# A change to a kernel

A Trainium2 kernel in raw Bass. Each change is traced through the code before it is run; then its result is given, and at the end why.

## The inputs

From the reference program:

~~~python
D_MODEL = 2048
BATCH = 1
SEQ = 256
DEPTH = 2
N_MIXERS = 2
N_LAYERS_A = (DEPTH + 1) // 2
N_LAYERS_B = DEPTH // 2
DSA_PATTERNS = ((128, 1), (512, 4), (2048, 16))
DSA_GROUPS = len(DSA_PATTERNS)
DSA_HEADS = 16
DSA_HEAD_DIM = 128
DSA_WIDTH = DSA_HEADS * DSA_HEAD_DIM
DSA_BLOCK = 128
DSA_IN = 3 * DSA_GROUPS * DSA_WIDTH + DSA_WIDTH
MLA_HEADS = 16
MLA_Q_RANK = 512
MLA_KV_RANK = 512
MLA_NOPE = 128
MLA_ROPE = 64
MLA_V = 128
MLA_WIDTH = MLA_HEADS * MLA_V
MLA_IN = MLA_Q_RANK + MLA_KV_RANK + MLA_ROPE + MLA_WIDTH
MLA_QBLOCK = 128
ROPE_THETA = 10000.0
RMS_EPS = 1e-6
LN_EPS = 1e-5
DEEPNORM_ALPHA = (2 * DEPTH) ** 0.25
DEEPNORM_BETA = (8 * DEPTH) ** -0.25
CHUNK = 64
EPS = 1e-6
NEG = -1e30
CONV_K = 4
HD_A = 128
W_A = D_MODEL // 2
H_A = W_A // HD_A
LOOKBACK = 8
BAND = (LOOKBACK + 1) * CHUNK
REL_MAX = 256
H_B = 4
W_B = D_MODEL // 2
HD_B = W_B // H_B
FORGET_BIAS = 3.0
W_C = D_MODEL // 2
N_BLK_C = 8
BLK_C = W_C // N_BLK_C
C_RG = 8.0
HD_D = 128
def setup_inputs(seed=0):
    out = dict(first_inputs(seed))
    for name, value in second_inputs(seed + 1).items():
        if name != "x":
            out[name + "_2"] = value
    return out
def setup_inputs(seed=0):
    import zlib
    import numpy as np
    out = dict(_drawn_inputs(seed))
    spreads = {}
    factors = {'mla_q_norm': 8.0,
     'mla_kv_norm': 8.0,
     'ev_qn_gain_2': 8.0,
     'ev_kn_gain_2': 8.0,
     'ev_rel_bias_2': 4.734,
     'od_conv_c_b_2': 4.293,
     'od_gate_b_2': 6.961,
     'od_onorm_2': 3.558}
    for name, (base, spread) in spreads.items():
        noise = np.random.default_rng([zlib.crc32(name.encode()), seed]).standard_normal(out[name].shape)
        drawn = base * np.exp(spread * noise) if base else spread * noise
        out[name] = jnp.asarray(drawn.astype(out[name].dtype))
    for name, factor in factors.items():
        out[name] = (out[name] * factor).astype(out[name].dtype)
    return out
~~~

## The kernel

This version passes the check below. Parts that the changes do not touch are left out, as marked.

~~~python
from contextlib import ExitStack
import math
import numpy as np
import concourse.bass as bass
import concourse.mybir as mybir
F32 = mybir.dt.float32
F32R = mybir.dt.float32r
I32 = mybir.dt.int32
ALU = mybir.AluOpType
ACT = mybir.ActivationFunctionType
AX = mybir.AxisListType
P = 128
D = 2048
S = 256
TB = S // P
KT = D // P
N = 512
# ... lines 18 to 26 left out
AHEAD = 3
# ... lines 28 to 34 left out
class Marks:
    def __init__(self, sem, names):
        self.sem, self.n, self.names = sem, 0, []
        for name in names.split():
            name, _, k = name.partition("*")
# ... lines 40 to 42 left out
    def up(self, name):
        assert self.names[self.n % len(self.names)] == name, (name, self.names[self.n % len(self.names)])
        self.n += 1
        return self.sem, 1
    def at(self, turn, name):
        return self.sem, turn * len(self.names) + self.place[name] + 1
    def all(self, turns):
        return self.sem, turns * len(self.names)
def run(side):
    for _ in side:
        pass
def turns(n):
    for _ in range(n):
# ... lines 56 to 100 left out
    for _ in side:
        for _ in range(n):
# ... lines 103 to 112 left out
def build_program(nc, a, out, layers=(0, 1, 2, 3)):
    assert tuple(layers) == (0, 1, 2, 3)
    ctx = ExitStack()
    with ctx:
# ... lines 117 to 120 left out
        def sem(name):
            return ctx.enter_context(nc.semaphore(name))
        raw = sb("raw", [P, 4, 4, N])
        whi = sb("whi", [P, 4, 2, N], F32R)
        wlo = sb("wlo", [P, 4, 2, N], F32R)
# ... lines 126 to 142 left out
        ps = ctx.enter_context(nc.psum_tensor("ps", [P, 8, N], F32))
        class Carve:
            def __init__(self, at=0):
                self.at = at
            def __call__(self, *shape):
# ... lines 148 to 151 left out
                if len(shape) > 1:
                    names = "abcd"[:len(shape)]
                    ap = ap.rearrange(f"p ({' '.join(names)}) -> p {' '.join(names)}", **dict(zip(names, shape)))
# ... lines 155 to 163 stand in the diff
            [sem("gw_in"), sem("alog_in"), sem("dtb_in"), sem("onorm_in")]
        const = marks("const", "zero ident ones nhalf")
        setup_d = marks("setup_d", "zero vec")
        setup_p = marks("setup_p", "vec")
        rope_d = marks("rope_d", "pos ang*2 k0 k1 r*3 lim rc gt sub end")
        rope_a, rope_p = marks("rope_a", "raw tab"), marks("rope_p", "tab")
        m0_g = marks("m0_g", "iota zero first0 first1 band0 band1 same1 same2")
        m0_d = marks("m0_d", "bits0 low0 high0 bits1 low1 high1")
        xt_p, xt_a, xt_d = marks("xt_p", "t"), marks("xt_a", "hi"), marks("xt_d", "lo")
        yt_p, yt_a, yt_d = marks("yt_p", "t"), marks("yt_a", "hi"), marks("yt_d", "lo")
# ... lines 174 to 190 left out
        ct_p, ct_a, ct_d = marks("ct_p", "t"), marks("ct_a", "hi"), marks("ct_d", "lo")
        e1_a = marks("e1_a", "out*4")
        p1_d, p1_g = marks("p1_d", "t r"), marks("p1_g", "cos")
        c2_d = marks("c2_d", "gq copy bias0 bias1")
        c2_g = marks("c2_g", "zero low high ones sel one")
        e2_a, e2_d = marks("e2_a", "q v tanh"), marks("e2_d", "gate")
        p2_a, p2_g, p2_p = marks("p2_a", "v sq copy*2"), marks("p2_g", "pow"), marks("p2_p", "turn*2")
# ... lines 198 to 307 left out
        class L3:
# ... lines 309 to 314 left out
            sp, sp1, sp2, tmp8, hgb = c(8), c(8), c(8), c(8), c(16)
# ... lines 316 to 342 left out
        places, at = {}, 0
        for name, _, n in rows:
# ... lines 345 to 349 left out
        GAINS = {2: "ev", 3: "od"}
        tokens = [slice(tb * P, (tb + 1) * P) for tb in range(TB)]
        def head_scales(h):
# ... lines 353 to 359 stand in the diff
            return n, [(lambda r, s=s: r[:, 2 * s:2 * s + 2, 0:n],
                        w[2 * pairs[2 * j + s] * P:2 * (pairs[2 * j + s] + 1) * P, c0:c0 + n]
                        .rearrange("(t p) n -> p t n", p=P)) for s in range(2)]
# ... lines 363 to 366 left out
        def by_block(w, c0, j):
            return N, [(lambda r, s=s: block_half(r[:, 2 * s:2 * s + 2]),
                        w[(8 * j + 4 * s) * P:(8 * j + 4 * s + 4) * P, c0:c0 + HALF].rearrange("(t p) n -> p t n", p=P))
# ... lines 370 to 375 stand in the diff
                            w[:, 2 * p * n + c:2 * p * n + c + m].rearrange("(t p) c -> p t c", p=P)) for o, c, m in places]
        def all_rows(w, c0, n):
            return n, [(lambda r, s=s: whole_half(r[:, 2 * s:2 * s + 2], n),
# ... lines 379 to 383 left out
        def few_high(h, n):
            return flat(whi[:, h % 4])[:, 0:16 * low_at(n)].rearrange("p (t n) -> p t n", t=8)[:, :, 0:n]
        def few_low(h, n):
            return flat(whi[:, h % 4])[:, 0:16 * low_at(n)].rearrange("p (t n) -> p t n", t=8)[:, :, low_at(n):low_at(n) + n]
        def few_both(h, n):
            return flat(whi[:, h % 4])[:, 0:16 * low_at(n)].rearrange("p (t n) -> p t n", t=8)[:, :, 0:low_at(n) + n]
# ... lines 390 to 413 left out
        def weights():
            for pair in range(8):
                cols = [pair * HALF + (3 * g + t) * D for g, t in L0.BLOCKS]
                for c in cols[0:6]:
                    yield from (by_block(L0.w, c, j) for j in range(2))
                for n in (6, 8):
                    yield from (by_columns(L0.w, cols[n:n + 2], j) for j in range(4))
            yield from last_weights(L0.w_out, 0)
            yield from (by_rows(L1.w, 0, N, j) for j in range(4))
            yield all_rows(L1.w, 1024, 64)
            for c0 in (512, *(1088 + N * s for s in range(4))):
                yield from (by_rows(L1.w, c0, N, j) for j in range(4))
            for quad in range(4):
                for p in range(2):
                    yield by_heads(L1.wq, 2 * quad + p, L1.QH)
                    yield by_heads(L1.wkv, 2 * quad + p, L1.KH)
            yield from last_weights(L1.w_out, 1)
            for pair in range(4):
                for t in (0, 2):
                    cols = [pair * HALF + t * L2.W, pair * HALF + (t + 1) * L2.W]
                    yield from (by_columns(L2.w, cols, j) for j in range(4))
                    if pair + t == 0:
                        yield all_rows(L2.w, 9 * L2.W, 8)
            for s in range(2):
                yield from (by_rows(L2.w, 8 * L2.W + s * N, N, j) for j in range(4))
            for head in range(4):
                for t in (4, 6):
                    cols = [head * HALF + t * L2.W, head * HALF + (t + 1) * L2.W]
                    yield from (by_columns(L2.w, cols, j) for j in range(4))
            yield from last_weights(L2.w_out, 2)
            yield all_rows(L3.w, 6 * L3.W, 16)
            for c0 in (0, N):
                yield from (by_rows(L3.w, c0, N, j) for j in range(4))
            for half in range(2):
                for pair in (2 * half, 2 * half + 1):
                    cols = [pair * HALF + 2 * L3.W, pair * HALF + 3 * L3.W]
                    yield from (by_columns(L3.w, cols, j) for j in range(4))
                    if pair == 2 * half:
                        yield from (by_rows(L3.w, 4 * L3.W + half * N, N, j) for j in range(4))
            for c0 in (L3.W, L3.W + N, 5 * L3.W, 5 * L3.W + N):
                yield from (by_rows(L3.w, c0, N, j) for j in range(4))
            yield from last_weights(L3.w_out, 3)
        nothing = iter(())
        widths = [n for n, _ in weights()]
        loaded = [0] * 4
# ... lines 459 to 471 stand in the diff
                if u >= 4:
                    sp.wait_ge(lo_done, 2 * (u - 4) + 2)
                for dst, src in halves:
                    sp.dma_start(dst(raw[:, u % 4]), src).then_inc(raw_in[u % 4], 16)
                if u == 3:
                    sp.dma_start(small[:, 8:8 + TB].bitcast(I32), a["positions"][0].rearrange("(p t) -> p t", t=TB),
                                 allow_slow_non_contiguous=True).then_inc(tab_in[0], 16)
                    sp.dma_start(L0.inv, row(a["inv_freq"], 96)).then_inc(tab_in[1], 16)
                if u == 8:
                    sp.wait_ge(*setup_d.at(0, "zero"))
                    for name, src, n in rows:
                        g, o = places[name] // P, places[name] % P
                        sp.dma_start(vrows[o:o + n, g, :], src).then_inc(vec_in, 16)
                if u in ROWS_AT:
                    q = ROWS_AT.index(u)
                    sp.wait_ge(*xt_p.at(7, "t"))
                    sp.dma_start(x[:, :, q * N:(q + 1) * N],
                                 a["x"][0].rearrange("(t p) d -> p t d", p=P)[:, :, q * N:(q + 1) * N]).then_inc(rows_in[q], 16)
            out_rows = out[0].rearrange("(t p) d -> p t d", p=P)
            for q in range(3):
                sp.wait_ge(*add_d.at(3, f"add{q}"))
                sp.dma_start(out_rows[:, :, q * N:(q + 1) * N], x[:, :, q * N:(q + 1) * N]).then_inc(x_out[q], 16)
            for tb in range(TB):
                sp.wait_ge(*add_d.at(3, f"add{3 + tb}"))
                sp.dma_start(out_rows[:, tb, 3 * N:D], x[:, tb, 3 * N:D]).then_inc(x_out[3 + tb], 16)
            for n in range(5):
                sp.wait_ge(x_out[n], 16)
        def tensor(pe):
            half = [0]
            def unit(side, k0, n, bank, start, stop, fine=False, then=None):
                for s in range(2):
                    h = half[0]
                    pe.wait_ge(lo_done, h + 1)
                    for l in range(2):
                        k = k0 + 2 * s + l
                        hi, lo = whi[:, h % 4, l, 0:n], wlo[:, h % 4, l, 0:n]
                        for tb in range(TB):
                            o = ps[:, bank + tb, 0:n]
                            pe.matmul(o, xh[:, k, tokens[tb]], hi, start=start and s + l == 0, stop=False)
                            pe.matmul(o, xh[:, k, tokens[tb]], lo, start=False, stop=False)
                            m = pe.matmul(o, xl[:, k, tokens[tb]], hi, start=False, stop=stop and s + l == 2)
                            if l == 1 and tb == TB - 1:
                                m.then_inc(half_done, 1)
# ... lines 515 to 519 left out
                    if s == 1 and then is not None:
                        then()
                    if not fine:
                        next(side, None)
            def block_by_rows(side, bank, wait_x):
# ... lines 525 to 535 stand in the diff
                                if k:
                                    pe.matmul(ps[:, bank + c, 0:S], lo[:, t, cols], xh[:, k, :], start=False, stop=False)
# ... lines 538 to 545 stand in the diff
                        half[0] += 1
                        next(side, None)
            def few_columns(side, n, bank, layer=None, between=None):
                for s in range(2):
                    h = half[0]
                    pe.wait_ge(lo_done, h + 1)
                    both_, hi = few_both(h, n), few_high(h, n)
                    for t in range(8):
                        k = 8 * s + t
                        if layer is not None and k % 2 == 0:
                            pe.wait_ge(*xt_d.at(8 * layer + k // 2, "lo"))
# ... lines 557 to 561 left out
                        if t == 7:
                            m.then_inc(half_done, 1)
# ... lines 564 to 566 left out
                    if s == 0 and between is not None:
# ... lines 568 to 571 left out
            def four(bank, src):
                for i in range(4):
                    m = pe.transpose(ps[:, bank, i * P:(i + 1) * P], src(i // 2, i % 2), ident[:, :])
                return m
            def keep_warm(n, bank):
                for _ in range(n):
# ... lines 578 to 584 stand in the diff
                    four(4 + g % 4, lambda l, tb: x[:, tb, (2 * g + l) * P:(2 * g + l + 1) * P]).then_inc(*xt_p.up("t"))
            def first_slab(layer):
                keep_warm(14, 7)
                turn_x(layer, (0,))
                keep_warm(6, 7)
                for g in range(8):
                    h = half[0]
                    pe.wait_ge(*xt_d.at(8 * layer + g, "lo"))
                    pe.wait_ge(lo_done, h + 1)
                    for l in range(2):
                        k = 2 * g + l
                        hi, lo = whi[:, h % 4, l], wlo[:, h % 4, l]
                        for tb in range(TB):
                            o = ps[:, tb, :]
                            pe.matmul(o, xh[:, k, tokens[tb]], hi, start=k == 0, stop=False)
                            pe.matmul(o, xh[:, k, tokens[tb]], lo, start=False, stop=False)
                            m = pe.matmul(o, xl[:, k, tokens[tb]], hi, start=False, stop=k == KT - 1)
                        if k == 0:
                            turn_x(layer, (1,))
                    m.then_inc(half_done, 1)
                    half[0] += 1
                    if g < 6:
                        turn_x(layer, (g + 2,))
            def turning_x(layer):
                def then(j):
                    return (lambda: turn_x(layer, (2 * j, 2 * j + 1))) if j < 3 else None
# ... lines 611 to 617 left out
            def turning_y(layer, ready):
                def then(j):
                    def turn():
                        for i in (2 * j, 2 * j + 1):
                            if i < EARLY[layer]:
                                if i >= 2:
                                    pe.wait_ge(*yt_d.at(8 * layer + i - 2, "lo"))
# ... lines 625 to 627 left out
            def last_unit(k0, bank):
                for tb in range(TB):
                    for s in range(2):
                        h = half[0] + s
                        pe.wait_ge(lo_done, h + 1)
                        for l in range(2):
                            k = k0 + 2 * s + l
                            hi, lo = whi[:, h % 4, l], wlo[:, h % 4, l]
# ... lines 636 to 639 left out
                        if tb:
                            m.then_inc(half_done, 1)
# ... lines 642 to 644 left out
            def last_product(layer, side, free, rest, ended, fine=False):
# ... lines 646 to 652 left out
                pe.wait_ge(*yt_d.at(8 * layer + EARLY[layer] - 1, "lo"))
                for u, (s, m) in enumerate(LAST_UNITS):
                    if u < 3 or u == 6:
                        pe.wait_ge(*yt_d.at(8 * layer + 2 * m + 1, "lo"))
# ... lines 657 to 681 left out
            def tables():
# ... lines 683 to 687 left out
                pe.wait_ge(*rope_a.at(0, "raw"))
# ... lines 689 to 695 left out
            def heads0(pair):
                yield
                for hh in range(2):
                    def scores():
                        for tb in range(TB):
                            for g in range(3):
                                q, k = L0.qk[:, 2 * g, hh, tokens[tb]], L0.qk[:, 2 * g + 1, hh, tokens[tb] if g else slice(0, S)]
                                o = slice((1 + g) * P, (2 + g) * P) if g else slice(0, S)
# ... lines 704 to 715 left out
                    if hh == 0:
                        pe.wait_ge(*p0_d.at(pair, "r5"))
                    yield from attend(2 * pair + hh, scores, turned, pv, 3, hh == 1)
# ... lines 719 to 728 stand in the diff
                    if s >= 2:
                        pe.wait_ge(*s0_d.at(pair, f"sum{s - 2}"))
                    elif pair:
# ... lines 732 to 738 left out
            last_product(0, heads0(7), [yt_d.at(5, "lo"), e0_a.all(8)], [], [hd_d.at(15, "fin")])
            def norms():
                pe.wait_ge(*rope_a.at(0, "raw"))
# ... lines 742 to 746 left out
            def unit_of_heads(side, kind):
                for s in range(2):
                    h = half[0]
                    pe.wait_ge(lo_done, h + 1)
                    for l in range(2):
                        k = 4 * kind + 2 * s + l
                        first, last = s + l == 0, s + l == 2
                        for g in range(2 if kind else 3):
                            o = ps[:, 2 * kind + g // 2, g % 2 * S:(g % 2 + 1) * S]
                            hi, lo = whi[:, h % 4, l, g * P:(g + 1) * P], wlo[:, h % 4, l, g * P:(g + 1) * P]
                            pe.matmul(o, hi, xh[:, k, :], start=first and g != 1, stop=False)
                            pe.matmul(o, lo, xh[:, k, :], start=False, stop=False)
                            m = pe.matmul(o, hi, xl[:, k, :], start=False, stop=last and g != 0)
                        if kind:
                            hi, lo = whi[:, h % 4, l, S:N], wlo[:, h % 4, l, S:N]
                            for tb in range(TB):
                                o = ps[:, 3, tb * S:(tb + 1) * S]
                                pe.matmul(o, xh[:, k, tokens[tb]], hi, start=first and tb == 0, stop=False)
                                pe.matmul(o, xh[:, k, tokens[tb]], lo, start=False, stop=False)
                                m = pe.matmul(o, xl[:, k, tokens[tb]], hi, start=False, stop=last and tb == 1)
                        if l == 1:
                            m.then_inc(half_done, 1)
# ... lines 769 to 801 left out
            def turning_c(s):
                def turn():
                    pe.wait_ge(*la_d.at(0, "norm"))
                    pe.wait_ge(*la_a.at(0, "rows"))
                    for g in range(2):
                        if s:
                            pe.wait_ge(*ct_d.at(g, "lo"))
                        four(4 + g, lambda l, tb: L1.cc[:, s, tb, (2 * g + l) * P:(2 * g + l + 1) * P]).then_inc(*ct_p.up("t"))
                return turn if s < 2 else None
            def early_y():
                yield from turns(3)
                for i in range(4):
                    if i:
                        pe.wait_ge(*yt_d.at(8 + i - 1, "lo"))
# ... lines 816 to 823 left out
            for quad in range(4):
# ... lines 825 to 831 left out
                for p in range(2):
                    for kind in range(2):
                        if p or quad:
                            pe.wait_ge(*e1_a.at(quad - 1 + p, f"out{2 * (1 - p) + kind}"))
                        else:
                            pe.wait_ge(*g1_a.at(2 + kind, "tanh"))
                            pe.wait_ge(*ct_d.at(1 + 2 * kind, "lo"))
# ... lines 839 to 869 left out
            def gate_vectors():
# ... lines 871 to 875 left out
                for name, src, o in (("rli", L2.li, 0), ("rlf", L2.lf, S)):
                    pe.transpose(ps[0:4, 7, o:o + P], src[:, 0], ident[:, :])
                    pe.transpose(ps[0:4, 7, o + P:o + S], src[:, 1], ident[:, :]).then_inc(*mg_p.up(name))
                yield from turns(5)
                pe.wait_ge(*mg_d.at(0, "e"))
                for name, src, o in (("acol", L2.ra, 0), ("ecol", L2.rb, 8)):
                    pe.transpose(ps[:, 7, o:o + 4], src[0:4, 0:P], ident[0:4, 0:4])
                    pe.transpose(ps[:, 7, o + 4:o + 8], src[0:4, P:S], ident[0:4, 0:4]).then_inc(*mg_p.up(name))
# ... lines 884 to 1067 left out
            pe.wait_ge(*xt_d.at(8 * 3 + 4, "lo"))
            few_columns(nothing, 16, Q, 3, between=lambda: turn_x(3, (6, 7)))
# ... lines 1070 to 1073 left out
                pe.wait_ge(*free[n])
                project(side, N, 2 * (n % 2), fine=True,
                        then=turning_y(3, [[z3_d.at(2, "z")], [], [], [], [z3_d.at(2, "mul")], []]) if n == 11 else None)
            last_product(3, side, [yt_d.at(29, "lo"), z3_d.at(3, "z")], [], [z3_d.at(3, "mul")], fine=True)
# ... lines 1078 to 1092 stand in the diff
            def unit_of_heads(side, then):
                next(side, None)
                split(half[0] + AHEAD)
                half[0] += 1
                next(side, None)
                split(half[0] + AHEAD)
# ... lines 1099 to 1102 left out
            def unit(side, fine=False, then=None):
                for s in range(2):
                    for step in range(3 if fine else 1):
                        if step == (1 if fine else 0):
                            split(half[0] + AHEAD)
# ... lines 1108 to 1111 left out
                    if s == 1 and then is not None:
# ... lines 1113 to 1115 left out
            def few_columns(side, between=None):
                for s in range(2):
                    split(half[0] + AHEAD)
                    for _ in range(4):
                        next(side, None)
                    half[0] += 1
                    if s == 0 and between is not None:
# ... lines 1123 to 1126 left out
            def turn_x(layer, groups=range(8)):
                for g in groups:
                    act.wait_ge(*xt_p.at(8 * layer + g, "t"))
                    if layer < 2:
                        m = act.copy(xh[:, 2 * g:2 * g + 2, :], ps[:, 4 + g % 4, :].rearrange("p (l t) -> p l t", l=2))
                    else:
                        for l in range(2):
                            k = 2 * g + l
                            m = act.activation(xh[:, k, :], ps[:, 4 + g % 4, l * S:(l + 1) * S], ACT.Copy,
                                               scale=vcol(GAINS[layer], 1, k))
                    m.then_inc(*xt_a.up("hi"))
# ... lines 1138 to 1141 left out
            def turn_y(layer, i):
                place, bank = y_place(layer, i)
                act.wait_ge(*yt_p.at(8 * layer + i, "t"))
                act.copy(in_order(layer, xh, place), turned_back(layer, bank)).then_inc(*yt_a.up("hi"))
# ... lines 1146 to 1183 left out
            def attend(h, parts, scale, pt, tbank, gap, last):
# ... lines 1185 to 1193 left out
                act.copy(pt, tbank).then_inc(*hd_a.up("pt"))
# ... lines 1195 to 1197 left out
            def gate(turn, src, c, scratch, half_scale=None):
                if half_scale is None:
                    act.activation(y[:, :, c], src, ACT.Copy, scale=0.5).then_inc(*g1_a.up("half"))
                    if turn:
                        act.wait_ge(*g1_d.at(turn - 1, "gate"))
                    act.activation(scratch, src, ACT.Tanh, scale=0.5).then_inc(*g1_a.up("tanh"))
# ... lines 1204 to 1224 left out
            def table_rows(tb):
                if tb == 0:
                    act.wait_ge(*rope_d.at(0, "end"))
                for hf in range(2):
                    sg = 1.0 if hf == 0 else -1.0
                    o = slice(hf * 64, hf * 64 + 64)
                    act.activation(L0.cosr[:, tb, o], L0.rc[:, tb, 0:64], ACT.Sin)
                    act.activation(L0.sinr[:, tb, o], L0.r[:, tb, 0:64], ACT.Sin, scale=sg)
                    o = slice(hf * 32, hf * 32 + 32)
                    act.activation(cosb[:, tb, o], L0.rc[:, tb, 64:96], ACT.Sin)
                    m = act.activation(sinb[:, tb, o], L0.r[:, tb, 64:96], ACT.Sin, scale=sg)
                if tb == 1:
                    m.then_inc(*rope_a.up("raw"))
            def tables():
# ... lines 1239 to 1244 left out
                act.copy(L0.cosa, ps[:, 6, 0:S])
                act.copy(L0.sina, ps[:, 6, S:N]).then_inc(*rope_a.up("tab"))
# ... lines 1247 to 1249 left out
            def heads0(pair):
# ... lines 1251 to 1253 left out
                for g in range(3):
                    m = act.copy(L0.vb[:, g], L0.h[:, 6 + g])
# ... lines 1256 to 1261 left out
                    yield from attend(2 * pair + hh, [L0.sm[:, 0], L0.sm[:, 1]], P ** -0.5, flat(L0.pt),
                                      flat4[:, 0:TB * N], 3, hh == 1)
            def beside0(pair, tables_):
# ... lines 1265 to 1274 stand in the diff
                    b = bank0(s)
                    if s < 6:
                        unit(side)
                        unit(side)
                        act.wait_ge(half_done, half[0])
                        if pair:
                            act.wait_ge(*p0_d.at(pair - 1, f"r{s}"))
                        act.copy(L0.h[:, s], ps[:, b:b + 2, 0:S]).then_inc(*e0_a.up(f"out{s}"))
                        continue
                    project(side, then=turning_y(0) if pair + s == 14 else None)
                    act.wait_ge(half_done, half[0])
                    if s == 6:
                        act.copy(L0.h[:, 6:8].rearrange("p b t c -> p t b c"),
                                 ps[:, b:b + 2, :].rearrange("p t (b c) -> p t b c", b=2)).then_inc(*e0_a.up("out6"))
                    else:
                        if pair:
                            act.wait_ge(*p0_d.at(pair - 1, "z"))
                        act.copy(L0.h[:, 8], ps[:, b:b + 2, 0:HALF])
# ... lines 1293 to 1295 left out
            def norms():
                act.wait_ge(*la_p.at(0, "tab"))
                for e in range(2):
                    for dst, o in ((L1.cost, 0), (L1.sint, S)):
                        m = act.copy(dst[64 * e:64 * e + 64].rearrange("p (i b) -> p i b", b=TB),
# ... lines 1301 to 1319 left out
            act.wait_ge(half_done, half[0])
            act.copy(L1.cc[:, 0], ps[:, 0:2, :]).then_inc(*la_a.up("out0"))
            few_columns(nothing)
            act.wait_ge(half_done, half[0])
            act.copy(L1.kr[0:64], ps[0:64, Q, 0:S])
            act.copy(L1.krl[0:64], ps[64:P, Q, 0:S]).then_inc(*la_a.up("rows"))
            project(nothing)
            act.wait_ge(half_done, half[0])
            act.copy(L1.cc[:, 1], ps[:, 2:4, :]).then_inc(*la_a.up("out2"))
# ... lines 1329 to 1343 left out
            for slab in range(4):
                project(side, then=turning_c if slab == 3 else None)
                act.wait_ge(half_done, half[0])
# ... lines 1347 to 1349 left out
            for quad in range(4):
# ... lines 1351 to 1357 left out
                for p in range(2):
                    for kind in range(2):
                        def evict():
                            act.wait_ge(half_done, half[0])
# ... lines 1362 to 1377 left out
            def attention2(pair):
# ... lines 1379 to 1381 left out
                act.copy(L2.v, L2.hv).then_inc(*p2_a.up("v"))
# ... lines 1383 to 1385 left out
                for n, (dst, g) in enumerate(((L2.qt, L2.gq), (L2.kt, vcol("kn", 1)))):
                    act.wait_ge(*p2_p.at(pair, f"turn{n}"))
                    act.activation(dst, ps[:, Q + 2 + n, :].rearrange("p (h t) -> p h t", h=2), ACT.Copy, scale=g) \
                        .then_inc(*p2_a.up(f"copy{n}"))
# ... lines 1390 to 1406 left out
            def mlstm(head):
# ... lines 1408 to 1411 left out
                act.copy(L2.va[:, :, 0:256], L2.hvo[:, :, 0:256]).then_inc(*p4_a.up("v"))
                for n, dst in enumerate((L2.mqt, L2.mkt)):
                    act.wait_ge(*p4_p.at(head, f"turn{n}"))
                    act.activation(dst, ps[:, Q + n, :].rearrange("p (k t) -> p k t", k=2), ACT.Copy,
                                   scale=256 ** -0.5 if n == 0 else 1.0).then_inc(*p4_a.up(f"copy{n}"))
# ... lines 1417 to 1426 left out
            act.wait_ge(half_done, half[0])
            act.copy(L2.grow[0:8], ps[0:8, Q, 0:S])
            act.copy(L2.growl[0:8], ps[32:40, Q, 0:S]).then_inc(*mg_a.up("rows"))
            for pair in range(4):
                side = attention2(pair - 1) if pair else later(2, gate_vectors())
                if pair:
                    project(side)
                    act.wait_ge(half_done, half[0])
# ... lines 1435 to 1440 left out
                act.wait_ge(half_done, half[0])
# ... lines 1442 to 1451 left out
            for s in range(2):
                project(side)
                act.wait_ge(half_done, half[0])
# ... lines 1455 to 1458 left out
            for head in range(4):
                side = mlstm(head - 1) if head else nothing
                project(side)
                act.wait_ge(half_done, half[0])
# ... lines 1463 to 1466 left out
                act.wait_ge(half_done, half[0])
# ... lines 1468 to 1475 left out
            def lru(pair):
# ... lines 1477 to 1483 left out
                act.copy(v.cp[:, :, L3.PAD:], ps[:, b, :].rearrange("p (n t) -> p n t", n=2)).then_inc(*rg_a[i].up("cp"))
# ... lines 1485 to 1518 left out
            def delta(pair):
# ... lines 1520 to 1528 left out
                def first_tap(n):
                    kind, dst = kinds[n]
# ... lines 1531 to 1560 left out
                act.copy(v.TRN[:, 1], ps[:, b, :]).then_inc(*da.up("st"))
                yield from to(56)
                act.wait_ge(*dp.at(r, "mt"))
                act.copy(flat(v.Mt), ps[:, b, :]).then_inc(*da.up("mt0"))
                for l in range(1, 7):
                    yield from to(56 + 6 * l)
                    act.wait_ge(*dp.at(r, f"t{l}"))
                    act.copy(flat(v.Mt), ps[:, b, :]).then_inc(*da.up(f"mt{l}"))
                    if l < 6:
                        yield from to(58 + 6 * l)
                        act.wait_ge(*dp.at(r, f"d{l}"))
                        act.copy(flat(v.M), ps[:, b + 1, :]).then_inc(*da.up(f"m{l}"))
# ... lines 1573 to 1595 left out
            few_columns(nothing, lambda: turn_x(3, (6, 7)))
            act.wait_ge(half_done, half[0])
            act.copy(L3.rdec[0:16], ps[0:16, Q, 0:S])
            act.copy(L3.rlow[0:16], ps[32:48, Q, 0:S]).then_inc(*dg_a.up("rows"))
# ... lines 1600 to 1622 left out
            for n, (arrived, which) in enumerate(((arrived_x, 0), (arrived_x, 1), (arrived_qk, 0), (arrived_v, 0), (arrived_qk, 1),
                                                  (arrived_qk, 2), (arrived_v, 1), (arrived_qk, 3), (arrived_z, 0),
                                                  (arrived_z, 1), (arrived_z, 2), (arrived_z, 3))):
                project(side, fine=True, then=turning_y(3) if n == 11 else None)
                act.wait_ge(half_done, half[0])
                arrived(which, 2 * (n % 2))
            last_product(3, side, fine=True)
# ... lines 1630 to 1636 stand in the diff
                hi = whi[:, h % 4, :, 0:n] if n > FEW else few_high(h, n)
                dve.tensor_tensor(wlo[:, h % 4, :, 0:n] if n > FEW else few_low(h, n),
                                  whole_half(raw[:, h // 2 % 4, 2 * (h % 2):2 * (h % 2) + 2], n),
                                  hi.bitcast(F32), ALU.subtract).then_inc(lo_done, 1)
            def unit_of_heads(side):
                next(side, None)
                split(half[0] + AHEAD)
                half[0] += 1
                next(side, None)
                split(half[0] + AHEAD)
# ... lines 1647 to 1649 left out
            def unit(side, fine=False, then=None):
                for s in range(2):
                    for step in range(3 if fine else 1):
                        if step == (2 if fine else 0):
                            split(half[0] + AHEAD)
# ... lines 1655 to 1658 left out
                    if s == 1 and then is not None:
# ... lines 1660 to 1662 left out
            def few_columns(side, between=None):
                for s in range(2):
                    split(half[0] + AHEAD)
                    for _ in range(4):
                        next(side, None)
                    half[0] += 1
                    if s == 0 and between is not None:
# ... lines 1670 to 1673 left out
            def turn_x(layer, groups=range(8)):
                for g in groups:
                    dve.wait_ge(*xt_a.at(8 * layer + g, "hi"))
                    if layer < 2:
                        m = dve.tensor_tensor(xl[:, 2 * g:2 * g + 2, :], ps[:, 4 + g % 4, :].rearrange("p (l t) -> p l t", l=2),
                                              xh[:, 2 * g:2 * g + 2, :].bitcast(F32), ALU.subtract)
                    else:
                        for l in range(2):
                            k = 2 * g + l
                            m = dve.scalar_tensor_tensor(out=xl[:, k, :], in0=ps[:, 4 + g % 4, l * S:(l + 1) * S],
                                                         scalar=vcol(GAINS[layer], 1, k), in1=xh[:, k, :].bitcast(F32),
                                                         op0=ALU.mult, op1=ALU.subtract)
                    m.then_inc(*xt_d.up("lo"))
# ... lines 1687 to 1690 left out
            def turn_y(layer, i):
                place, bank = y_place(layer, i)
                dve.wait_ge(*yt_a.at(8 * layer + i, "hi"))
                dve.tensor_tensor(in_order(layer, xl, place), turned_back(layer, bank),
                                  in_order(layer, xh, place).bitcast(F32), ALU.subtract).then_inc(*yt_d.up("lo"))
# ... lines 1696 to 1703 left out
            def last_product(layer, side, alpha, fine=False):
# ... lines 1705 to 1711 left out
                def add(q):
                    b = out_bank(q)
                    c = slice(q * N, (q + 1) * N)
                    dve.wait_ge(half_done, half[0])
# ... lines 1716 to 1723 left out
                def last_add(tb):
# ... lines 1725 to 1729 left out
                    else:
                        dve.wait_ge(half_done, half[0])
# ... lines 1732 to 1835 left out
            def angles():
# ... lines 1837 to 1846 left out
                dve.tensor_scalar(L0.kk, L0.kk, magic, None, ALU.subtract).then_inc(*rope_d.up("k1"))
# ... lines 1848 to 1886 left out
            def rope0(pair):
                for n in range(6):
# ... lines 1889 to 1897 left out
                    for a_, b_ in ((slice(0, 64), slice(64, P)), (slice(64, P), slice(0, 64))):
# ... lines 1899 to 1917 left out
                        return m
                    parts = [(ps[:, Q + tb, :], L0.mask[:, tb], L0.sm[:, tb]) for tb in range(TB)]
                    yield from attend(2 * pair + hh, parts, P ** -0.5, fin, 3, hh == 1)
# ... lines 1921 to 1930 stand in the diff
                    if s < 6:
                        unit(side)
                        unit(side)
# ... lines 1934 to 1996 left out
            def turning_c(s):
                def turn():
                    for g in range(2):
# ... lines 2000 to 2005 left out
                        m.then_inc(*ct_d.up("lo"))
# ... lines 2007 to 2058 left out
            def gate_vectors():
# ... lines 2060 to 2079 left out
                dve.tensor_tensor_scan(L2.rb[0:4], L2.rone[0:4], L2.rlf[0:4], 0.0, ALU.mult, ALU.subtract).then_inc(*mg_d.up("scan"))
                dve.wait_ge(*mg_d.at(0, "scan"))
                dve.tensor_tensor(L2.ra[0:4], L2.rli[0:4], L2.rb[0:4], ALU.subtract).then_inc(*mg_d.up("diff"))
# ... lines 2083 to 2143 left out
            m.then_inc(*c2_d.up("copy"))
            dve.wait_ge(*c2_d.at(0, "copy"))
# ... lines 2146 to 2204 left out
            def delta(pair):
# ... lines 2206 to 2209 left out
                KINDS = (("q", v.QT), ("k", v.KT), ("v", v.VT))
                def conv(n, j):
                    kind, dst = KINDS[n]
# ... lines 2213 to 2216 left out
                def silu(n):
                    kind, dst = KINDS[n]
# ... lines 2219 to 2284 left out
                dve.tensor_tensor(v.u[:, :, 1], v.u[:, :, 1], two(b + 1), ALU.subtract).then_inc(*dd.up("a10"))
# ... lines 2286 to 2308 left out
            def delta_gates():
# ... lines 2310 to 2314 left out
                dve.tensor_scalar(L3.sp, lam, -1.0, 0.0, ALU.mult, ALU.max).then_inc(*c3_d.up("relu"))
# ... lines 2316 to 2329 left out
                dve.tensor_tensor(L3.gg, L3.gg, L3.gtmp, ALU.add).then_inc(*dg_d.up("sp"))
                dve.wait_ge(*dg_d.at(0, "sp"))
# ... lines 2332 to 2337 left out
                for tb in range(TB):
                    dve.tensor_tensor_scan(L3.rdec[0:8, tokens[tb]], L3.rone[0:8, tokens[tb]], L3.rg[0:8, tokens[tb]], 0.0,
                                           ALU.mult, ALU.subtract).then_inc(*dg_d.up(f"dec{tb}"))
# ... lines 2341 to 2346 left out
                dve.tensor_tensor(L3.sp, L3.sp, L3.tmp8, ALU.add).then_inc(*c3_d.up("sp"))
                dve.wait_ge(*c3_d.at(0, "sp"))
                dve.tensor_scalar(L3.sp1, L3.sp, -4.0, None, ALU.mult).then_inc(*c3_d.up("sp1"))
                dve.tensor_scalar(L3.sp2, L3.sp, -8.0, None, ALU.mult).then_inc(*c3_d.up("sp2"))
                dve.wait_ge(*c3_d.at(0, "sp2"))
                dve.tensor_scalar(L3.sp, L3.sp, 4.0, None, ALU.mult).then_inc(*c3_d.up("sp4"))
# ... lines 2353 to 2389 left out
        def gpsimd(pool):
# ... lines 2391 to 2402 left out
            for tb in range(TB):
                m = L0.mask[:, tb, 0:S].rearrange("p (b k) -> p b k", b=TB)
                pool.affine_select(out=m, in_=m, compare_op=ALU.is_ge, fill=NEG, base=tb,
                                   pattern=[[-1, TB], [-2, P]], channel_multiplier=2).then_inc(*m0_g.up(f"first{tb}"))
            for tb in range(TB):
                m = L0.mask[:, tb, 0:S].rearrange("p (b k) -> p b k", b=TB)
                pool.wait_ge(*m0_g.at(0, f"first{tb}"))
# ... lines 2410 to 2516 left out
        def _(eng):
            tensor(eng)
        @block.scalar
        def _(eng):
            scalar(eng)
        @block.vector
        def _(eng):
            vector(eng)
        @block.gpsimd
        def _(eng):
            gpsimd(eng)
        @block.sync
        def _(eng):
# ... lines 2530 to 2548 left out
~~~

## The check

Each version is built for the chip and then run in the instruction-level simulator with its race detector on. The run must end, and the outputs must be finite and agree with the reference within bounds. A version can fail by a data race, a semaphore race, a deadlock, NaN or inf, wrong values, a read of memory that it has not written, or a refusal by the build. The simulator fills memory that was never written with NaN and refuses most reads of bytes that still belong to an earlier tile.

## Change 1, to the kernel above

~~~diff
--- before.py
+++ after.py
@@ -155,9 +155,10 @@
                 return ap
         raw_in = [sem(f"raw_in{j}") for j in range(4)]
         hi_done, lo_done, half_done = sem("hi_done"), sem("lo_done"), sem("half_done")
-        x_in = [sem(f"x_in{q}") for q in range(4)]
+        x_in = [sem(f"x_in{g}") for g in range(8)]
         rows_in = [sem(f"rows_in{q}") for q in range(4)]
-        first_in = [sem(f"first_in{h}") for h in range(4)]
+        first_in = [sem(f"first_in{g}") for g in range(8)]
+        first_hi, first_lo = sem("first_hi"), sem("first_lo")
         x_out = [sem(f"x_out{q}") for q in range(5)]
         vec_in, tab_in = sem("vec_in"), [sem("pos_in"), sem("inv_in")]
         ln_in, l2_in, l3_in = [sem("lng_in"), sem("lnb_in")], [sem("relb_in"), sem("ifb_in")], \
@@ -353,7 +354,7 @@
             return [small[:, 16 + 8 * (h % 4) + 2 * i:18 + 8 * (h % 4) + 2 * i] for i in range(4)]
         def x_there(layer, g):
             if layer == 0:
-                return x_in[g // 2], 16 * TB
+                return x_in[g], 16
             return ln_d.at(layer - 1, f"x{g}") if layer < 3 else add_d.at(2, f"add{(0, 1, 2, 4)[g // 2]}")
         flat4 = ps[:, Q:Q + 4, :].rearrange("p b n -> p (b n)")
         def by_rows(w, c0, n, j, pairs=IN_ORDER):
@@ -370,6 +371,9 @@
                        for s in range(2)]
         def block_half(v):
             return flat(v).rearrange("p (t n) -> p t n", n=HALF)
+        def first_piece(tile, g):
+            h = g // 2
+            return block_half(tile[:, h] if tile is not raw else raw[:, h // 2, 2 * (h % 2):2 * (h % 2) + 2])[:, 2 * (g % 2):2 * (g % 2) + 2]
         def by_heads(w, p, n):
             places = [(e * P, e * n, P) for e in range(2)] + [(S + e * (n - P), e * n + P, n - P) for e in range(2)]
             return 2 * n, [(lambda r, o=o, m=m: r[:, :, o:o + m],
@@ -459,13 +463,11 @@
         for n_, (_, parts_) in enumerate(weights()):
             loaded.append(loaded[n_] + (16 * len(parts_) if n_ >= 2 else 0))
         def sync(sp):
-            first = [half_ for _, halves in list(weights())[0:2] for half_ in halves]
-            for q in range(4):
-                for tb in range(TB):
-                    sp.dma_start(x[:, tb, q * N:(q + 1) * N],
-                                 a["x"][0].rearrange("(p t) d -> p t d", t=TB)[:, tb, q * N:(q + 1) * N]).then_inc(x_in[q], 16)
-                dst, src = first[q]
-                sp.dma_start(dst(raw[:, q // 2]), src).then_inc(first_in[q], 16)
+            first = [src for _, halves in list(weights())[0:2] for _, src in halves]
+            for g in range(8):
+                c = slice(g * S, (g + 1) * S)
+                sp.dma_start(x[:, :, c], a["x"][0].rearrange("(p t) d -> p t d", t=TB)[:, :, c]).then_inc(x_in[g], 16)
+                sp.dma_start(first_piece(raw, g), first[g // 2][:, 2 * (g % 2):2 * (g % 2) + 2]).then_inc(first_in[g], 16)
             for u, (_, halves) in enumerate(weights()):
                 if u < 2:
                     continue
@@ -525,11 +527,16 @@
                 for u in range(2):
                     for s in range(2):
                         h = half[0]
-                        if wait_x:
-                            pe.wait_ge(*xt_d.at(2 * h + 1, "lo"))
-                        pe.wait_ge(lo_done, h + 1)
+                        if not wait_x:
+                            pe.wait_ge(lo_done, h + 1)
                         hi, lo = block_half(whi[:, h % 4]), block_half(wlo[:, h % 4])
                         for t in range(4):
+                            g = 2 * h + t // 2
+                            if wait_x and t % 2 == 0:
+                                pe.wait_ge(*xt_d.at(g, "lo"))
+                                pe.wait_ge(lo_done if t else first_lo, h + 1)
+                            if wait_x and h + t == 1:
+                                turn_x(0, (1,))
                             k = 8 * u + 4 * s + t
                             for c in range(2):
                                 cols = slice(c * P, (c + 1) * P)
@@ -538,8 +545,8 @@
                                 m = pe.matmul(ps[:, bank + c, :], hi[:, t, cols], xx[:, :, k, :], start=k == 0, stop=k == KT - 1)
                                 if k == 0:
                                     m = pe.matmul(ps[:, bank + c, 0:S], lo[:, t, cols], xh[:, k, :], start=False, stop=False)
-                            if wait_x and t == 1 and h < 2:
-                                turn_x(0, (2 * h + 4, 2 * h + 5))
+                            if wait_x and t % 2 and g < 6:
+                                turn_x(0, (g + 2,))
                             if t == 1:
                                 next(side, None)
                         m.then_inc(half_done, 1)
@@ -578,7 +585,7 @@
                     pe.matmul(ps[:, bank, 0:P], ident[:, :], ident[:, :], start=True, stop=True)
             def turn_x(layer, groups=range(8)):
                 for g in groups:
-                    if layer in (1, 2) or g % 2 == 0:
+                    if layer < 3 or g % 2 == 0:
                         pe.wait_ge(*x_there(layer, g))
                     if g >= 4:
                         pe.wait_ge(*xt_d.at(8 * layer + g - 4, "lo"))
@@ -719,10 +726,9 @@
             def beside0(pair, tables_):
                 return beside(paced(heads0(pair - 1), 3) if pair else tables_, 54, paced(rope0(pair), 3))
             pe.wait_ge(*const.at(0, "ident"))
-            keep_warm(10, 3)
-            turn_x(0, (0, 1))
-            keep_warm(4, 3)
-            turn_x(0, (2, 3))
+            keep_warm(7, 3)
+            turn_x(0, (0,))
+            keep_warm(7, 3)
             for pair in range(8):
                 side = beside0(pair, tables())
                 for s in range(8):
@@ -1078,15 +1084,11 @@
         def scalar(act):
             half = [0]
             def split(h):
-                if h >= 2 * len(widths):
+                if not 4 <= h < 2 * len(widths):
                     return
                 u = h // 2
-                if h < 4:
-                    act.wait_ge(first_in[h], 16)
-                else:
-                    act.wait_ge(raw_in[u % 4], loaded[u + 4])
-                if h >= 4:
-                    act.wait_ge(half_done, h - 3)
+                act.wait_ge(raw_in[u % 4], loaded[u + 4])
+                act.wait_ge(half_done, h - 3)
                 n = widths[u]
                 act.copy(whi[:, h % 4, :, 0:n] if n > FEW else few_high(h, n),
                          whole_half(raw[:, u % 4, 2 * (h % 2):2 * (h % 2) + 2], n)).then_inc(hi_done, 1)
@@ -1265,10 +1267,15 @@
                 return beside(paced(heads0(pair - 1), 3) if pair else tables_, 54, paced(rope0(pair), 3))
             act.wait_ge(*const.at(0, "ones"))
             act.activation(small[:, 10:11], ones[:, 0:1], ACT.Sin)
-            for h in range(AHEAD):
-                turn_x(0, (2 * h, 2 * h + 1))
-                split(h)
-            turn_x(0, (6, 7))
+            def piece(g):
+                act.wait_ge(first_in[g], 16)
+                act.copy(first_piece(whi, g), first_piece(raw, g)).then_inc(hi_done if g % 2 else first_hi, 1)
+            for g in range(2):
+                turn_x(0, (g,))
+                piece(g)
+            for g in range(2, 8):
+                piece(g)
+                turn_x(0, (g,))
             for pair in range(8):
                 side = beside0(pair, tables())
                 for s in range(8):
@@ -1630,7 +1637,7 @@
         def vector(dve):
             half = [0]
             def split(h):
-                if h >= 2 * len(widths):
+                if not 4 <= h < 2 * len(widths):
                     return
                 dve.wait_ge(hi_done, h + 1)
                 n = widths[h // 2]
@@ -1921,10 +1928,16 @@
             def beside0(pair, tables_):
                 return beside(paced(heads0(pair - 1), 3) if pair else tables_, 54, paced(rope0(pair), 3))
             dve.memset(vrows, 0.0).then_inc(*setup_d.up("zero"))
-            for h in range(AHEAD):
-                turn_x(0, (2 * h, 2 * h + 1))
-                split(h)
-            turn_x(0, (6, 7))
+            def piece(g):
+                dve.wait_ge(hi_done if g % 2 else first_hi, g // 2 + 1)
+                dve.tensor_tensor(first_piece(wlo, g), first_piece(raw, g), first_piece(whi, g).bitcast(F32), ALU.subtract) \
+                    .then_inc(lo_done if g % 2 else first_lo, 1)
+            for g in range(2):
+                turn_x(0, (g,))
+                piece(g)
+            for g in range(2, 8):
+                piece(g)
+                turn_x(0, (g,))
             for pair in range(8):
                 side = beside0(pair, tables())
                 for s in range(8):
~~~

### Trace

1. The hunks, in order.
   - Semaphores: `x_in` and `first_in` grow from 4 to 8 each; `first_hi` and `first_lo` are new.
   - `x_there`: layer 0 waits for `x_in[g]` at 16.
   - New view `first_piece(tile, g)` on `raw`, `whi`, `wlo`.
   - `sync`: eight x DMAs of 256 columns and eight weight DMAs of two k-rows.
   - `block_by_rows`: waits per group g, a `turn_x(0, (1,))` under `h + t == 1`, and `turn_x(0, (g + 2,))` at odd t. It touches banks 4 to 7, `xt_p`, `xt_d`, `first_lo`, `lo_done`.
   - `turn_x` on PE waits for x at every g when layer < 3.
   - PE prologue: only group 0 is turned before the block.
   - ACT and DVE: `split` skips h < 4, and `piece(g)` takes its place, interleaved with `turn_x`.

2. Views. For g = 5, h = 2, `raw[:, 1, 0:2]` is 2 x 512 = 1024 elements, which `block_half` makes [4, 256]; slice 2:4 leaves [2, 256]. `whi[:, 2]` flattens the same way. The source is [P, 4, 256] from `by_block`, cut 2:4 to match. The x DMA writes [P, 2, 256] from a source of the same shape. These shapes agree. The new copies and subtractions are SBUF to SBUF on ACT and DVE, which both may read and write SBUF.

3. DMA counts. Each `x_in[g]` and each `first_in[g]` belongs to one DMA, and its wait asks for 16. The Trainium skill's DMA page says that the full 16 means the data has landed, so nothing is shared in flight here.

4. Weight pieces. ACT `piece(0)` waits `first_in[0]` and raises `first_hi` to 1; `piece(1)` raises `hi_done` to 1; `piece(6)` makes `first_hi` 4 and `piece(7)` makes `hi_done` 4. DVE waits `g // 2 + 1` on the matching semaphore: 1, 1, 2, 2 and so on up to 4, 4. PE at t = 0 waits `first_lo >= h + 1`, and at t = 2 `lo_done >= h + 1`. For h = 3 both are 4. The two halves of a slot are each covered.

5. Does a later `split` still line up? With `AHEAD = 3`, half 0 calls `split(3)`, which returns, as `piece(6)` and `piece(7)` have written slot 3. Half 1 calls `split(4)`: ACT waits `half_done >= 1`, and DVE waits `hi_done >= 5`, met by the fifth increment. The reload of `raw[:, 0]` at u = 4 waits `lo_done >= 2`, which piece 3 raises; pieces 0 to 2 precede it on DVE's FIFO queue. `loaded` counts only units from 2, so the first DMAs stay outside it. Nothing is short.

6. Can the prologue deadlock? PE turns group 0, so `xt_p` is 1. ACT turns it, makes piece 0, then waits `xt_p >= 2` for group 1. PE at h = 0, t = 0 waits `xt_d` 1 and `first_lo` 1, both available, and runs k = 0. At t = 1, `h + t == 1` issues group 1, giving `xt_p` = 2. At the end of t = 1, g = 0, so group 2 follows (3). At t = 2, g = 1: `xt_d` 2 and `lo_done` 1 come from `turn_x(0, (1,))` and `piece(1)`. After t = 3 comes group 3 (4). No cycle.

7. Is group 1 turned only once? The condition is `wait_x and h + t == 1`, with `h = half[0]`. `half[0] += 1` stands at the end of each s, so h takes 0, 1, 2, 3 across the block. The sum is 1 at (h, t) = (0, 1), and also at (1, 0). At (1, 0), g = 2; PE waits `xt_d.at(2, "lo")` and `first_lo >= 2`, then calls `turn_x(0, (1,))` a second time. `xt_p` has the single name "t", so the assertion in `up` holds and the build sees nothing. The suspicion stands.

8. Effect on bank 5. The second turn writes group 1 into bank 4 + 1 = 5. The first one's readers, ACT then DVE, finished before `xt_d` reached 3, which PE has just waited for. This write alone is ordered.

9. Effect on the count. PE's turns and `xt_p` after each: group 0 is 1, group 1 is 2, group 2 is 3, group 3 is 4, group 1 again is 5, group 4 is 6, group 5 is 7, group 6 is 8, group 7 is 9. ACT's `turn_x(0, (4,))` waits `xt_p.at(4, "t")`, which is 4 + 0 + 1 = 5. The repeat of group 1 meets it.

10. What follows for group 4. ACT runs `piece(4)` and then copies `ps[:, 4, :]` to `xh[:, 8:10, :]` once `xt_p` is 5. PE still has the matmuls of k = 4 and k = 5 ahead, and only after t = 1 of h = 1 does it transpose group 4 into bank 4. That write waits for `x_in[4]` and `xt_d.at(0, "lo")`, which is 1 and old. Nothing orders it after or before ACT's read of bank 4, nor DVE's read in `xl[:, 8:10, :]`. A PE write and an ACT read of one bank are unordered; the Trainium skill's PSUM page calls such an overlap a collision in the same bank and quadrant, with no arbitration. It holds on any schedule.

11. The values. If ACT reads first, bank 4 still holds group 0, so `xh` for k = 8, 9 gets columns of group 0. Groups 5, 6 and 7 are met one increment early in the same manner, as are later layers' turns, since the surplus never goes away.

12. x itself. Sync waits `xt_p.at(7, "t")`, value 8, before overwriting x. That is now reached after group 6, so PE's transpose of group 7 may read x columns 1792 to 2047 while the q = 3 row DMA writes them. A second unordered pair.

13. Totals. Ten semaphores are added against the 256 on the core, of which some are reserved; the full list is left out, so no refusal can be derived from it. No surplus increment can block a wait of the `>=` kind, so a hang does not come from this.

14. Weighing. The duplicate turn is certain, being fixed by the loop indices. Its first consequence is the unordered access to PSUM bank 4 between PE's group 4 transpose and the ACT and DVE reads; wrong values come only behind it. All `xt_p` increments come from one engine in order, so a data race is the likelier report than a semaphore race. The forecast is a data race on bank 4.

Verdict before the run: it fails with a data race (chance of passing: 3 in 100).

### Result

The version failed with a data race.

~~~text
PsumBankConflict: PSUM bank conflict (core 0): Activation READ(ps) and the earlier PE WRITE(ps) both use PSUM bank 4, partitions 0-31, and nothing orders them: the earlier instruction is PE instruction #62 and engine Activation is only synchronized with PE instructions through #50.
Prior Instruction I-127 :  PE Matmult out=[dt.float32@ps_set+2432:[[4096, 128], [1, 128]]] in=[dt.float32@ident_set:[[128, 128], [1, 128]], dt.float32@x_set+3200:[[4096, 128], [1, 128]]] start_tensor_calc=True stop_tensor_calc=True is_transpose=True tile_size=(128, 128) tile_position=(0, 0)  update:S[xt_p]++1
Current Instruction I-13444 : ACT TensorCopy wait:S[xt_p]>=5 out=[dt.float32r@xx_set+2048:[[8192, 128], [1, 512]]] in=[dt.float32@ps_set+2048:[[4096, 128], [1, 512]]]  update:S[xt_a]++1
~~~

## Trying a fix

Step 7 found it: `h + t == 1` also holds at h = 1, t = 0. That surplus increment meets ACT's `wait:S[xt_p]>=5` before PE instruction #62, the group 4 transpose, writes bank 4; Activation is synchronized with PE only through #50. The guard must admit h = 0, t = 1 alone.

~~~diff
--- before.py
+++ after.py
@@ -536,5 +536,5 @@
                                 pe.wait_ge(*xt_d.at(g, "lo"))
                                 pe.wait_ge(lo_done if t else first_lo, h + 1)
-                            if wait_x and h + t == 1:
+                            if wait_x and h == 0 and t == 1:
                                 turn_x(0, (1,))
                             k = 8 * u + 4 * s + t
~~~

Groups 0 to 7 are now each turned once, so `xt_p` reaches 5 only with group 4 and 8 only with group 7. That also restores sync's wait before x is overwritten. Groups 6 and 7 are turned in h = 2, later than before; the left-out yields in `tables` could make PE wait for `rope_a` too soon. The paced side work makes such a deadlock unlikely, and the other counts balance. Chance of passing: 88 in 100.

The patched version passed the check.

The run confirms that the narrowed test removes the race and that the worry about the left-out yields of `tables`, a guess at unseen lines, did not come true. It does not test the x rewrite alone, and the patched version was not run on a chip. The patch cures the fault: it adds no wait and gives up no overlap. Pieces and per-group turns stay, and the printed lines show no other place to mend.

## Why change 1 failed

The deciding rule is that a wait for at least a count cannot tell whose increment met it. The PSUM page of the Trainium skill adds that overlapping accesses by two engines to one bank and quadrant are not arbitrated, and that such a read can return wrong data. On a chip the values could therefore be wrong, also by ACT copying group 0's old contents if it runs first (not run). Before the change, `t == 1 and h < 2` tested the indices separately, so groups 4 to 7 were each turned once; the prologue had turned groups 0 to 3.

The trace in hindsight. The trace's forecast was right. Step 7 decided it by finding the second trip at (1, 0), and steps 9 and 10 carried the surplus count to bank 4. Step 12 overreaches with "A second unordered pair": it rests on the left-out `ROWS_AT`. The q = 3 row DMA also follows `sp.wait_ge(lo_done, 2 * (u - 4) + 2)`. At u = 7 that asks for 8, and `lo_done` 8 needs `half_done` 4, which the last matmul of h = 3 raises, after PE has turned group 7; `half_done` 3 would not do, since it is attached to a matmul issued before that turn. The pair is unordered at most for an earlier u, which no printed line shows. In the patched version `xt_p` reaches 8 only with group 7, so that doubt is gone, though the result does not test it apart.

To carry over. When a change issues a semaphore-raising step under a condition on loop indices, such as a test of their sum, list every combination of indices that satisfies it, then recount which increment meets each later absolute wait.
